# A change to a kernel

A Trainium2 kernel in raw Bass. Each change is traced through the code before it is run; then its result is given, and at the end why.

## The inputs

From the reference program:

~~~python
D_MODEL = 1024
BATCH = 1
SEQ = 512
DEPTH = 1
CHUNK = 64
N_LEFT_CHUNKS = 8
BAND = (N_LEFT_CHUNKS + 1) * CHUNK
D_MIX = D_MODEL
D_ATTN = D_MIX // 2
HEAD_DIM = 64
N_HEADS = D_ATTN // HEAD_DIM
D_POOL = D_MIX - D_ATTN
POOL_WINDOWS = (2, 4, 8, 16)
N_POOL_GROUPS = len(POOL_WINDOWS)
POOL_GROUP_DIM = D_POOL // N_POOL_GROUPS
REL_CLIP = 128
N_REL = 2 * REL_CLIP + 1
D_FF = 2816
D_IN = 3 * D_ATTN + D_POOL
EPS = 1e-6
NEG_INF = -1e30
N_DIFF_HEADS = 4
DIFF_HEAD_DIM = 64
DIFF_V_DIM = 2 * DIFF_HEAD_DIM
DIFF_WIDTH = N_DIFF_HEADS * DIFF_V_DIM
N_MLSTM_HEADS = 4
MLSTM_QK_DIM = 64
MLSTM_V_DIM = 128
MLSTM_WIDTH = N_MLSTM_HEADS * MLSTM_V_DIM
MIX_WIDTH = DIFF_WIDTH + MLSTM_WIDTH
CONV_WIDTH = 4
Q_BLOCK = 128
D_FF_2 = 4 * D_MODEL
ROPE_THETA = 10000.0
IN_WIDTH = sum(IN_SIZES)
IN_OFFSETS = tuple(int(o) for o in np.cumsum(IN_SIZES)[:-1])
CONV_CH = 2 * N_MLSTM_HEADS * MLSTM_QK_DIM
_drawn_inputs = setup_inputs
def setup_inputs(seed=0):
    out = dict(first_inputs(seed))
    for name, value in second_inputs(seed + 1).items():
        if name != "x":
            out[name + "_2"] = value
    return out
def setup_inputs(seed=0):
    import zlib
    import numpy as np
    out = dict(_drawn_inputs(seed))
    spreads = {}
    factors = {'q_norm': 4.405, 'k_norm': 4.821, 'conv_b_2': 8.0, 'b_igate_2': 8.0, 'lambda_k2_2': 6.17}
    for name, (base, spread) in spreads.items():
        noise = np.random.default_rng([zlib.crc32(name.encode()), seed]).standard_normal(out[name].shape)
        drawn = base * np.exp(spread * noise) if base else spread * noise
        out[name] = __import__('jax').numpy.asarray(drawn.astype(out[name].dtype))
    for name, factor in factors.items():
        out[name] = (out[name] * factor).astype(out[name].dtype)
    return out
~~~

## The kernel

This version passes the check below. Parts that the changes do not touch are left out, as marked.

~~~python
from contextlib import ExitStack
import numpy as np
import concourse.bass as bass
from concourse import mybir
ALU = mybir.AluOpType
ACT = mybir.ActivationFunctionType
F32 = mybir.dt.float32
F32R = mybir.dt.float32r
P = 128
S = 512
TT = S // P
D = 1024
# ... lines 13 to 15 left out
N_REL, REL_ROW = 257, 384
# ... lines 17 to 21 left out
MH = 4
# ... lines 23 to 27 left out
RING = 4
# ... lines 29 to 82 left out
                      ("f3_up0", HALF), ("f3_up1", HALF)])
GEN, _ = numbered([("f1", 8), ("m1", 8), ("f2", 8), ("m2", 8), ("f3", 32)])
X_NEW, _ = numbered([("input", 8), ("f2", 8), ("post", 4)])
X_ORDER = (0, 1, 6, 7, 3, 2, 4, 5)
X_TURNED, _ = numbered([("input", 8), ("m2", 8)])
TOKEN_SQ, _ = numbered([("input", 4), ("mix", 8), ("x", 4), ("out", 8)])
TOKEN_STD, _ = numbered([("mix", 4), ("out", 4)])
F3_ORDER = (0, 4, 1, 5, 2, 6, 3, 7)
SQ, _ = numbered([("m1", 8), ("f2", 8), ("m2", 16)])
SPREAD, _ = numbered([("f1", 1), ("m1", 1), ("f2", 1), ("m2", 1)])
NORM = {n: i for i, n in enumerate(["m1", "f2", "m2"])}
GAINS = ["ffn1_norm", "mix_norm", "ffn2_norm", "final_norm", "norm_mix_pre_2", "norm_mlp_pre_2"]
def build(nc, t):
    with ExitStack() as ctx:
        def sb(name, shape, dt=F32, stack=ctx):
            return stack.enter_context(nc.sbuf_tensor(name, shape, dt))
        def sem(name):
            return ctx.enter_context(nc.semaphore(name))
        with ExitStack() as s:
            x = sb("x", [P, DT, S], F32, s)
        x_low = sb("x_low", [P, DT, S], F32R)
        part = []
# ... lines 105 to 111 stand in the diff
            with ExitStack() as s:
                w_raw.append(sb(f"w_raw{r}", [P, 1024], F32, s))
            w_low.append(sb(f"w_low{r}", [P, 1024], F32R))
        w_high = [sb(f"w_high{r}", [P, 1024], F32R) for r in range(RING)]
        const = sb("const", [P, C_ALL])
        gains = sb("gains", [P, len(GAINS), DT])
        ones_r = sb("ones_r", [P, P], F32R)
        rstd = sb("rstd", [P, S])
        sq = sb("sq", [P, 2, S])
        sq_sum = sb("sq_sum", [P, 2, S])
        std_col = sb("std_col", [P, 2 * TT])
        r_col = sb("r_col", [P, 4 * TT])
        eps_col = sb("eps_col", [P, 1])
        head_std = sb("head_std", [P, TT * 2 * HEADS])
        head_rstd = sb("head_rstd", [P, TT * 2 * HEADS])
        mix_ss = sb("mix_ss", [P, 2, TT])
        mix_std = sb("mix_std", [P, TT])
        mix_r = sb("mix_r", [P, TT])
        pre_ss = sb("pre_ss", [P, TT])
        pre_q = sb("pre_q", [P, 2, TT])
        out_ss = sb("out_ss", [P, 2, TT])
        out_std = sb("out_std", [P, TT])
# ... lines 134 to 172 left out
        with ExitStack() as s:
# ... lines 174 to 187 left out
            with ExitStack() as s2:
# ... lines 189 to 195 left out
                c_acc = sb("c_acc", [P, 4, S], F32, s2)
# ... lines 197 to 204 left out
        x_tok = over[2][:, 0:8, :].rearrange("p a b -> p (a b)").rearrange("p (t d) -> p t d", t=TT)
        qk_raw = over[2][:, 8:16, :]
        by_token = lambda a: a.rearrange("p a b -> p (a b)").rearrange("p (t d) -> p t d", t=TT)
        mixed = by_token(over[2][:, 0:8, :])
        x_turn = by_token(over[2][:, 8:16, :])
# ... lines 210 to 216 left out
            return bank[(2, 4, 6, 4)[t] + n // 4][:, n % 4 * P:(n % 4 + 1) * P]
        def f3_half(t, c):
            return over[1][:, (12 if c else 4) + t, :]
        def f3_out(t, c):
            return over[1][:, (8 if c else 0) + t, :]
        def f3_in(k):
            return (part[1][:, k, :], part[1][:, 8 + k, :]) if k < 4 else (f3_rest[:, k - 4, :], f3_rest[:, k, :])
        def out2_bank(c, t):
            return bank[(6, 7, 1, 0)[t] if c else t]
        def f3_bank(c, t):
            return bank[(RES["f3_dn0"] + t) % BANKS if c else 4 + t]
        o_diff = over[1][:, 4:8, :]
        mqk_raw = x[:, 0:4, :]
        gate_o = x[:, 0:4, :]
        mv_raw = x[:, 4:8, :]
        plain = over[2][:, 8:13, :].rearrange("p a b -> p (a b)").rearrange("p (b n) -> p b n", n=P)
        def pool_bank(j):
            return bank[3 + j]
        def plain_unit(c, q):
            first, step = (15 - 5 * q, 6) if c else (q + 1, 5)
            return plain[:, first:first + step * q + 1:step, :]
# ... lines 238 to 243 stand in the diff
        def num_bank(h, j):
            return (6, 7, 1)[(2 * h + j // 2) % 3]
        bank = [ctx.enter_context(nc.psum_tensor(f"bank{i}", [P, S], F32)) for i in range(8)]
        landed = [sem(f"landed{r}") for r in range(RING)]
        x_in = [sem(f"x_in{c}") for c in range(4)]
        ident_in, const_in = sem("ident_in"), sem("const_in")
        small_in, rel_in = sem("small_in"), sem("rel_in")
        bias_in = [sem(f"bias_in{n}") for n in range(4)]
        rel_padded, rel_stored, rel_repeated, bias_cleared = sem("rel_padded"), sem("rel_stored"), sem("rel_repeated"), sem("bias_cleared")
        consts_made, small_made = sem("consts_made"), sem("small_made")
        w_hi, w_lo, w_used = sem("w_hi"), sem("w_lo"), sem("w_used")
        acc_ready, acc_free = sem("acc_ready"), sem("acc_free")
        x_new, xt_hi, xt_lo = sem("x_new"), sem("xt_hi"), sem("xt_lo")
        sq_ready, sq_added = sem("sq_ready"), sem("sq_added")
        stat_ready, std_ready, rcol_ready, recip_ready = sem("stat_ready"), sem("std_ready"), sem("rcol_ready"), sem("recip_ready")
        bc_ready, rstd_ready = sem("bc_ready"), sem("rstd_ready")
        z_ready, s_ready, t_ready, hid_hi, hid_done = sem("z_ready"), sem("s_ready"), sem("t_ready"), sem("hid_hi"), sem("hid_done")
        ev_hi = sem("ev_hi")
        v1 = sem("dve_step")
        pool_step = sem("pool_step")
        gate_in, gain_in, lam_made, lam_summed = sem("gate_in"), sem("gain_in"), sem("lam_products_ready"), sem("lam_summed")
# ... lines 265 to 275 left out
        def split3(pe, out, a_hi, a_lo, b_hi, b_lo, start, stop, new_block=False):
            mm = pe.matmul(out, a_hi, b_hi, start=start, stop=False)
            if new_block:
                mm.then_inc(w_used, 1)
            pe.matmul(out, a_hi, b_lo, start=False, stop=False)
            return pe.matmul(out, a_lo, b_hi, start=False, stop=stop)
# ... lines 282 to 356 left out
        h_turned, h_rows_hi, h_rows_lo = sem("head_rstd_turned"), sem("head_rows_hi"), sem("head_rows_lo")
        e_rturned, e_rows_hi, e_rows_lo = sem("d_rstd_turned"), sem("d_rows_hi"), sem("d_rows_lo")
        select_made, select4_made = sem("head_select_made"), sem("select4_made")
        a_score, a_biased, a_exp, a_turned, a_thi, a_tlo, a_weighed, a_ohi, a_olo = (sem(n) for n in (
            "scores_ready", "scores_biased", "exp_ready", "probs_turned", "turned_hi",
            "turned_lo", "values_weighed", "head_out_hi", "head_out_lo"))
        a_recip, a_spread, a_spread_out, a_normed = sem("sums_inverted"), sem("inverses_spread"), sem("inverses_copied"), sem("head_out_normed")
        far_copied = sem("far_copied")
        pool_done, pd_hi, pd_lo = sem("pooled"), sem("pooled_hi"), sem("pooled_lo")
        x_scaled = sem("x_scaled")
        g_abs, g_exp, g_ln, g_rows, g_turn, g_cols = (sem(n) for n in (
            "gate_abs", "gate_exp", "gate_ln", "gate_rows_ready", "gate_turned", "gate_cols_ready"))
        rope_in_sem = sem("rope_tables_in")
        rows_filled = sem("rows_filled")
        tables_scaled = sem("rope_tables_scaled")
        r_perm, r_cos = [sem("rope_swapped0"), sem("rope_swapped1")], sem("rope_cos_ready")
        r_full = sem("rope_ready")
        e_score, e_biased, e_exp, e_prob, e_turned, e_kept, e_out, e_sq, e_copied, e_stat, e_var, e_std, e_rec, e_bc, e_full, e_hi, e_lo = (
            sem("d_" + n) for n in ("scores_ready", "scores_masked", "exp_ready", "probs_ready", "probs_turned",
                                    "turned_kept", "out_ready", "sq_ready", "out_copied", "stat_added",
                                    "variance_ready", "std_ready", "rstd_ready", "bc_ready", "normed", "normed_hi", "normed_lo"))
# ... lines 378 to 383 stand in the diff
                                    "normed", "normed_hi", "normed_lo"))
        block = ctx.enter_context(nc.Block())
        @block.sync
        def _(sp):
            sp.dma_start(const[:, 0:P], t["const"][:, 0:P]).then_inc(ident_in, 16)
            for c in range(4):
                cols = slice(2 * P * c, 2 * P * (c + 1))
                sp.dma_start(x_tok[:, :, cols], t["x"][0].rearrange("(t p) d -> p t d", p=P)[:, :, cols]).then_inc(x_in[c], 16)
                if c == 0:
                    fetch(sp, 0, w_dram["ffn1_w_gate"][:, :, 0:P])
            fetch(sp, 1, w_dram["ffn1_w_up"][:, :, 0:P])
            sp_up(sp, "f1_up0", ("ffn1_w_gate", "ffn1_w_up"), 0, HALF)
            sp_down(sp, "f1_dn0", "ffn1_w_down", 0, HALF)
            sp_up(sp, "f1_up1", ("ffn1_w_gate", "ffn1_w_up"), HALF, FT - HALF)
            sp_down(sp, "f1_dn1", "ffn1_w_down", HALF, FT - HALF)
            sp_cols(sp, "qk", "w_in", 8, 0)
            sp_rows(sp, "v", "w_in", S * 2)
            for j in range(4):
                fetch(sp, BLK["u"] + j, w_dram["w_in"][:, :, 3 * S + (3 - j) * P:3 * S + (4 - j) * P])
            fetch(sp, BLK["poolw"], t["pool_w"][0].rearrange("g c d -> c g d"))
            sp_cols(sp, "out1", "w_out", 8, 0)
# ... lines 405 to 456 left out
        def _(act):
            def load(dst, src):
                SMALL.append(1)
# ... lines 460 to 488 left out
            def split_hi(b, it=None, step=0):
# ... lines 490 to 500 left out
                for piece in block_parts(b, it):
                    last = act.copy(piece(w_high[b % RING]), piece(w_raw[b % RING]))
                last.then_inc(w_hi, 1)
            def residual(sqk, n, g, dst):
                act.activation(dst[:, n, :], x[:, n, :], ACT.Identity, scale=gains[:, g, n:n + 1]).then_inc(xt_hi, 1)
                if sqk is not None:
                    square(sqk + n, x[:, n, :])
            def square(i, src, scale=1.0):
                if i >= 2:
                    act.wait_ge(sq_added, i - 1)
                act.activation(sq[:, i % 2, :], src, ACT.Square, scale=scale).then_inc(sq_ready, 1)
            def norm_std(name):
# ... lines 513 to 517 left out
                act.activation(std_col[:, 0:TT], bank[4][:, 0:TT], ACT.Sqrt, scale=1.0 / D, bias=eps_col[:]).then_inc(std_ready, 1)
# ... lines 519 to 567 left out
            act.activation(mix_std[:, 0:1], eps_col[:], ACT.Identity, scale=1.0).then_inc(ev_hi, 1)
            act.wait_ge(gain_in, 16)
            for n in range(DT):
                act.wait_ge(x_turned, X_TURNED["input"] + n + 1)
                act.activation(part[0][:, n, :], x_bank(n)[:], ACT.Identity, scale=gains[:, 0, n:n + 1]).then_inc(xt_hi, 1)
# ... lines 573 to 575 left out
            for t_ in range(TT):
                act.wait_ge(token_sq, TOKEN_SQ["input"] + t_)
                act.activation(square_row, x_tok[:, t_, :], ACT.Square, scale=float(D) ** -0.5,
# ... lines 579 to 583 left out
            def ffn(f, hid):
# ... lines 585 to 587 left out
                def each(n):
# ... lines 589 to 595 left out
                    else:
                        act.activation(x[:, n, :], y_tmp[:, n % 2, :], ACT.Identity, scale=gains[:, 3, n:n + 1]).then_inc(x_new, 1)
# ... lines 598 to 629 left out
            act.activation(head_std[:], bank[4][:, 0:TT * 2 * HEADS], ACT.Sqrt, scale=1.0 / 64, bias=eps_col[:]).then_inc(h_std, 1)
# ... lines 631 to 636 left out
            def a_expo(u):
# ... lines 638 to 641 left out
                act.activation(a_p[:, u % 3, 0:n], a_s[:, u % 2, 0:n], ACT.Exp, scale=-1.0,
# ... lines 643 to 667 left out
            for w in range(2 * HEADS):
# ... lines 669 to 679 left out
                if w in (5, 8, 12):
                    pooled_hi((5, 8, 12).index(w))
                if w in (1, 4, 8, 12):
                    split_hi(BLK["u"] + (1, 4, 8, 12).index(w) + AHEAD)
            def pool_out_hi(j):
                g = 3 - j
                act.wait_ge(acc_ready, RES["poolw"] + j + 1)
                act.activation(part[1][:, 4 + j, :], pool_bank(j)[:], ACT.Identity, scale=pool_gain[:, g:g + 1]).then_inc(ev_hi, 1)
# ... lines 688 to 703 left out
            def x_copy(g):
                t_, half = divmod(g, 2)
                act.wait_ge(x_turned, X_TURNED["m2"] + g + 1)
                act.activation(x_turn[:, t_, half * S:(half + 1) * S], bank[4 + half][:], ACT.Identity,
                               scale=r_col[:, t_:t_ + 1]).then_inc(x_kept, 1)
# ... lines 709 to 717 left out
            act.activation(std_col[:, TT:2 * TT], r_col[:, 3 * TT:4 * TT], ACT.Sqrt, scale=1.0 / D, bias=eps_col[:]).then_inc(std_ready, 1)
# ... lines 719 to 722 left out
            act.activation(scan[:, 2, 0:S], scan[:, 2, 0:S], ACT.Exp, scale=-1.0).then_inc(g_exp, 1)
            act.wait_ge(g_exp, 1)
            act.activation(scan[:, 2, 0:S], scan[:, 2, 0:S], ACT.Ln, bias=1.0).then_inc(g_ln, 1)
            def rope_in(i):
# ... lines 727 to 729 left out
                act.activation(rope_y[:, i % 4, :], bank[(RES["dqk"] + i) % BANKS][:], ACT.Copy,
                               scale=-0.125 if i < 4 else 1.0).then_inc(acc_free, 1)
# ... lines 732 to 744 left out
            for i in range(TT):
                act.wait_ge(acc_ready, RES["dv"] + i + 1)
                act.activation(over[2][:, i, :], bank[(RES["dv"] + i) % BANKS][:], ACT.Identity,
                               scale=r_col[:, TT + i:TT + i + 1]).then_inc(acc_free, 1)
            def d_expo(u):
                n = (u // 2 % TT + 1) * P
                act.wait_ge(e_biased, u + 1)
                if u >= 6:
                    act.wait_ge(e_turned, u // 2 - 2)
                act.activation(d_p[:, u % 6, 0:n], d_s[:, u % 2, 0:n], ACT.Exp, scale=-1.0,
                               bias=d_min[:, u:u + 1], accum_out=d_sum[:, u:u + 1]).then_inc(e_exp, 1)
            def d_square(h):
                act.wait_ge(e_out, h + 1)
                if h >= 2:
                    act.wait_ge(e_stat, h - 1)
                act.activation(sq[:, h % 2, :], bank[h % 2][:], ACT.Square).then_inc(e_sq, 1)
                act.copy(o_diff[:, h, :], bank[h % 2][:]).then_inc(e_copied, 1)
            def value_raw(k):
                act.wait_ge(acc_ready, RES["mv"] + k + 1)
                act.activation(mv_raw[:, k, :], bank[3][:], ACT.Identity, scale=r_col[:, TT + k:TT + k + 1]).then_inc(acc_free, 1)
            def m_expo(u):
                h, k = divmod(u, TT)
                act.wait_ge(m_diag, h + 1)
                if u >= 3:
                    act.wait_ge(m_prod, u - 2)
                last = act.activation(m_e[:, u % 3, 0:P], m_dm[:, h % 2, k, :], ACT.Exp, bias=a_col[:, k, h:h + 1])
                if k < TT - 1:
                    last = act.activation(m_e[:, u % 3, P:S - k * P], bank[0][:, (k + 1) * P:], ACT.Exp, bias=a_col[:, k, h:h + 1])
# ... lines 773 to 780 stand in the diff
                act.wait_ge(acc_free, RES["mv"] + k + 1)
                act.copy(mv_plain[:, k, :, 0:P], mv_raw[:, k, :].rearrange("p (h c) -> p h c", h=MH)).then_inc(mv_ready, 1)
            act.wait_ge(x_spilled, 16 * TT)
            for w in range(4 * DH + 8):
                if w in (0, 2, 4, 6, 8):
                    split_hi(BLK["mqk"] + w // 2 + AHEAD)
                if w in (11, 13, 15, 19):
                    value_raw((11, 13, 15, 19).index(w))
                if w < 4 * DH:
                    d_expo(2 * w)
                    d_expo(2 * w + 1)
                if w == 9:
                    split_hi(BLK["mv"] + 3)
                if 2 <= w < 4 * DH + 2:
                    d_keep_turned(w - 2)
# ... lines 796 to 803 stand in the diff
                    split_hi(BLK["mo"])
                if w == 21:
                    split_hi(BLK["mo"] + 1)
                if w == 22:
                    m_expo(0)
                if w >= 11 and (w - 11) % TT == 0:
                    d_square((w - 11) // TT)
            value_copy(0)
            value_copy(1)
            def m_squares(h, half):
                act.wait_ge(m_ncp, 2 * h + half + 1)
                for j in (2 * half, 2 * half + 1):
                    i = TT * h + j
                    if i >= 8:
                        act.wait_ge(m_nsq, i - 7)
                    act.activation(m_sqs[:, i % 8, :], m_num[:, h, half, j % 2 * MV:j % 2 * MV + P], ACT.Square, scale=float(P) ** -0.5,
                                   accum_out=m_ss[:, i:i + 1]).then_inc(m_nsq, 1)
            def gate_tanh(i):
                act.wait_ge(acc_free, RES["mo"] + i + 1)
                act.activation(gate_o[:, i, :], gate_o[:, i, :], ACT.Tanh, scale=0.5).then_inc(mo_tanh, 1)
            def d_normed_hi(h):
                act.wait_ge(e_full, h + 1)
                act.copy(part[1][:, 4 + h, :], d_full[:, h % 2, :]).then_inc(e_hi, 1)
            for u in range(MH * TT + 5):
# ... lines 828 to 837 left out
                if u in (2, 6, 9, 12, 15):
                    split_hi(BLK["mo"] + 2 + (2, 6, 9, 12, 15).index(u))
# ... lines 840 to 847 left out
            for h in range(MH):
                act.wait_ge(m_norm, h + 1)
                act.activation(part[0][:, h, :], m_full[:, h % 2, :], ACT.Identity, scale=mlstm_gain[:, h:h + 1]).then_inc(m_hi, 1)
# ... lines 851 to 854 left out
            def mix_square(c, t_):
# ... lines 856 to 858 left out
                act.activation(sq[:, t_ % 2, :], out2_bank(c, t_)[:], ACT.Square, scale=float(D) ** -0.5,
# ... lines 860 to 864 left out
            def mix_hi(t_):
                for i, n in enumerate(F3_ORDER):
# ... lines 867 to 870 left out
                    act.activation(f3_in(n)[0][:, t_ * P:(t_ + 1) * P], turn_bank(t_, n),
                                   ACT.Identity, scale=gains[:, 5, n:n + 1]).then_inc(xt_hi, 1)
            def x_square(t_):
                act.wait_ge(x_new, X_NEW["post"] + t_ + 1)
                act.wait_ge(token_sq, TOKEN_SQ["x"] + t_)
                act.activation(square_row, x_rows[:, t_, :], ACT.Square, scale=float(D) ** -0.5,
# ... lines 877 to 905 left out
            def out_square(c, t_):
                act.wait_ge(o_sum, TT * c + t_ + 1)
                act.wait_ge(token_sq, TOKEN_SQ["out"] + max(TT * c + t_ - 1, 0))
                act.activation(sq[:, t_ % 2, :], f3_half(t_, c), ACT.Square, scale=float(D) ** -0.5,
# ... lines 910 to 918 left out
            for t_ in range(TT):
                out_square(1, t_)
                act.wait_ge(token_sq, TOKEN_SQ["out"] + TT + t_ + 1)
                act.activation(out_std[:, t_:t_ + 1], out_ss[:, 1, t_:t_ + 1], ACT.Sqrt, scale=pre_q[:, 1, t_:t_ + 1],
                               bias=out_ss[:, 0, t_:t_ + 1]).then_inc(token_std, 1)
        @block.vector
        def _(dve):
# ... lines 926 to 930 left out
            def split_lo(b, it=None, step=0):
# ... lines 932 to 937 left out
                for piece in block_parts(b, it):
                    last = dve.tensor_tensor(piece(w_low[b % RING]), piece(w_raw[b % RING]), piece(w_high[b % RING]).bitcast(F32),
                                             ALU.subtract)
                last.then_inc(w_lo, 1)
# ... lines 942 to 944 left out
            def residual_lo(gen, n, g, dst):
                dve.wait_ge(xt_hi, GEN[gen] + n + 1)
                dve.scalar_tensor_tensor(dst[:, 8 + n, :], x[:, n, :], gains[:, g, n:n + 1], dst[:, n, :].bitcast(F32),
                                         ALU.mult, ALU.subtract).then_inc(xt_lo, 1)
# ... lines 949 to 956 left out
            def up(name, dst, gated, head=None):
                per = 2 if gated else 4
                tiles = FT - HALF if (gated and name.endswith("1")) else HALF
                def turn(it):
                    for j in range(per):
# ... lines 962 to 988 left out
                        dve.tensor_tensor(low_of(dst, place, idx, it), ff_t[:, j % 2, :], place.bitcast(F32), ALU.subtract).then_inc(hid_done, 1)
# ... lines 990 to 1012 left out
            for n in range(DT):
                dve.wait_ge(xt_hi, GEN["f1"] + n + 1)
                dve.scalar_tensor_tensor(part[0][:, 8 + n, :], x_bank(n)[:], gains[:, 0, n:n + 1], part[0][:, n, :].bitcast(F32),
                                         ALU.mult, ALU.subtract).then_inc(xt_lo, 1)
# ... lines 1017 to 1024 left out
            def pad_rows():
# ... lines 1026 to 1030 left out
                last = rel_rows[:, N_REL - 1:N_REL].copy()
                backwards = bass.AP(last.tensor, last.offset, [list(last.ap[0]), [-1, N_REL]])
                dve.tensor_scalar(rel_back[:, REL_ROW - N_REL:], backwards, far[:], -1.0, ALU.subtract, ALU.mult).then_inc(rel_padded, 1)
# ... lines 1034 to 1037 left out
            def small_products():
                dve.wait_ge(small_in, 16 * len(SMALL))
                for i in range(2):
                    last = dve.tensor_tensor(lam_pr[0:64, i:i + 1], lam_in[0:64, 2 * i:2 * i + 1],
                                             lam_in[0:64, 2 * i + 1:2 * i + 2], ALU.mult)
                last.then_inc(lam_made, 1)
# ... lines 1044 to 1046 left out
            def lam_finish():
                dve.wait_ge(ev_hi, 3)
                link(dve.tensor_tensor(neg_lam[:], lam_ex[:, 1:2], lam_ex[:, 0:1], ALU.subtract))
# ... lines 1050 to 1085 left out
            dve.tensor_tensor(head_rows[32:32 + 2 * HEADS, :], bank[5][0:2 * HEADS, :], head_rows[0:2 * HEADS, :].bitcast(F32),
                              ALU.subtract).then_inc(h_rows_lo, 1)
            for i in range(8):
# ... lines 1089 to 1091 left out
                dve.scalar_tensor_tensor(over[1][:, i, :], qk_raw[:, i, :], qk_gain[:, i // 4:i // 4 + 1],
                                         bank[6 + i % 2][:], ALU.mult, ALU.mult).then_inc(qk_full_ready, 1)
            for i in range(TT):
                acc = result(RES["v"] + i)
                dve.tensor_scalar(over[2][:, i, :], acc[:], r_col[:, i:i + 1], None, ALU.mult).then_inc(acc_free, 1)
            def a_min_of(u):
# ... lines 1098 to 1104 left out
                dve.tensor_tensor_reduce(out=a_s[:, u % 2, 0:n], in0=bank[4 + u % 2][:, 0:n],
                                         in1=bias[:, h % 4, S - n:S], scale=1.0, scalar=3e38, op0=ALU.add,
# ... lines 1107 to 1123 left out
            def a_pair_lo(p):
                dve.wait_ge(a_ohi, p + 1)
                dve.tensor_tensor(part[1][:, 8 + p, :], a_full[:, p % 2, :], part[1][:, p, :].bitcast(F32), ALU.subtract).then_inc(a_olo, 1)
            def pooled_lo(j):
                dve.wait_ge(pd_hi, j + 1)
                dve.tensor_tensor(part[1][:, 12 + j, :], u_pad[:, 3 - j, PAD:], part[1][:, 4 + j, :].bitcast(F32),
                                  ALU.subtract).then_inc(pd_lo, 1)
# ... lines 1131 to 1134 left out
            for w in range(2 * HEADS):
# ... lines 1136 to 1150 left out
                if w in (5, 8, 12):
                    pooled_lo((5, 8, 12).index(w))
                if w in (1, 4, 8, 12):
                    split_lo(BLK["u"] + (1, 4, 8, 12).index(w) + AHEAD)
            def pool_out_lo(j):
# ... lines 1156 to 1158 left out
                dve.scalar_tensor_tensor(part[1][:, 12 + j, :], pool_bank(j)[:], pool_gain[:, g:g + 1], part[1][:, 4 + j, :].bitcast(F32),
                                         ALU.mult, ALU.subtract).then_inc(acc_free, 1)
# ... lines 1161 to 1199 left out
            def gate_rows(part_):
                if part_ == 0:
                    dve.wait_ge(g_ln, 1)
                    dve.wait_ge(rows_filled, 1)
                    link(dve.tensor_tensor(logf, logf, scan[:, 2, :], ALU.subtract))
                    link(dve.tensor_tensor_scan(f_sum, logf, const[0:MH, C_SEL4:C_SEL4 + S], 0.0, ALU.add, ALU.min))
                if part_ == 1:
                    link(dve.scalar_tensor_tensor(a_row, i_raw, gate_b[0:MH, 0:1], f_sum, ALU.add, ALU.subtract))
                    link(dve.tensor_tensor_scan(m_row, a_row, a_row, 0.0, ALU.max, ALU.max))
                if part_ == 2:
                    link(dve.tensor_scalar(max_rows[0:MH, :], m_row, -1.0, None, ALU.mult))
                    link(dve.scalar_tensor_tensor(max_rows[32:32 + MH, :], m_row, -1.0, max_rows[0:MH, :].bitcast(F32), ALU.mult, ALU.subtract))
# ... lines 1212 to 1218 left out
            def rope_sum(i):
                dve.wait_ge(r_perm[i % 2], 64 * (i // 2 + 1))
                link(dve.tensor_tensor(rope_w[:, i % 2, :], rope_w[:, i % 2, :], const[:, C_SIN:C_SIN + S], ALU.mult))
                dve.wait_ge(r_cos, i + 1)
                dve.tensor_tensor(over[1][:, i, :], rope_c[:, i % 2, :], rope_w[:, i % 2, :], ALU.add).then_inc(r_full, 1)
# ... lines 1224 to 1239 left out
            def d_min_of(u):
                n = (u // 2 % TT + 1) * P
                dve.wait_ge(e_score, u + 1)
                if u >= 2:
                    dve.wait_ge(e_exp, u - 1)
                dve.tensor_tensor_reduce(out=d_s[:, u % 2, 0:n], in0=bank[4 + u % 2][:, 0:n],
                                         in1=d_mask[:, S - n:S], scale=1.0, scalar=3e38, op0=ALU.add,
# ... lines 1247 to 1255 left out
            def convolve(i):
                o, y = c_acc[:, i, :], mqk_raw[:, i, :]
                link(dve.tensor_scalar(o, y, conv_w[:, CONV - 1, i:i + 1], conv_b[:, i:i + 1], ALU.mult, ALU.add))
                for back in range(1, CONV):
                    ins = dve.scalar_tensor_tensor(o[:, back:], y[:, 0:S - back], conv_w[:, CONV - 1 - back, i:i + 1], o[:, back:], ALU.mult, ALU.add)
                    if back < CONV - 1:
                        link(ins)
                ins.then_inc(c_sum, 1)
            def m_diag_of(h):
                dve.wait_ge(m_bc, h + 1)
                if h >= 2:
                    dve.wait_ge(m_exp, TT * (h - 1))
                dve.tensor_tensor(m_dm[:, h % 2, :, :], bank[0][:].rearrange("p (k n) -> p k n", n=P),
                                  const[:, C_MASKT:C_MASKT + P].rearrange("p (a n) -> p a n", a=1).broadcast_to([P, TT, P]),
                                  ALU.add).then_inc(m_diag, 1)
            def m_weigh(u):
                n = S - u % TT * P
                dve.wait_ge(m_exp, u + 1)
                dve.wait_ge(m_score, u + 1)
                if u >= WSLOTS:
                    dve.wait_ge(m_pv, (u - WSLOTS) // TT * TT + TT)
                dve.tensor_tensor(weight_of(u), m_e[:, u % 3, 0:n], bank[4 + u % 2][:, 0:n], ALU.mult).then_inc(m_prod, 1)
            def m_copy(h, half):
                dve.wait_ge(m_pv, TT * h + 2 * half + 2)
                dve.tensor_copy(m_num[:, h, half, :], bank[num_bank(h, 2 * half)][:, 0:2 * MV]).then_inc(m_ncp, 1)
            def conv_silu(i):
# ... lines 1282 to 1290 stand in the diff
                    d_min_of(2 * w)
                    d_min_of(2 * w + 1)
                if w in (0, 2, 4, 6, 8):
                    split_lo(BLK["mqk"] + w // 2 + AHEAD)
                if 1 <= w <= 4 * DH:
                    d_combine(w - 1)
                if w == 9:
                    split_lo(BLK["mv"] + 3)
                if w in (1, 3, 5, 7):
                    i = w // 2
                    dve.wait_ge(acc_ready, RES["mqk"] + i + 1)
                    dve.tensor_tensor(mqk_raw[:, i, :], bank[3][:], rstd[:], ALU.mult).then_inc(acc_free, 1)
                if w in (2, 4, 6, 8):
                    dve.wait_ge(acc_free, RES["mqk"] + w // 2)
# ... lines 1305 to 1312 stand in the diff
                if w == 22:
                    split_lo(BLK["mo"] + 1)
            dve.wait_ge(e_out, DH)
            dve.memset(mv_plain[:, :, :, P:MV], 1.0).then_inc(mv_ready, 1)
            def d_normed(h):
                dve.wait_ge(e_bc, h + 1)
                if h >= 2:
                    dve.wait_ge(e_lo, h - 1)
                dve.scalar_tensor_tensor(d_full[:, h % 2, :], o_diff[:, h, :], diff_gain[:], bank[2][:],
                                         ALU.mult, ALU.mult).then_inc(e_full, 1)
            def d_normed_lo(h):
                dve.wait_ge(e_hi, h + 1)
                dve.tensor_tensor(part[1][:, 12 + h, :], d_full[:, h % 2, :], part[1][:, 4 + h, :].bitcast(F32),
                                  ALU.subtract).then_inc(e_lo, 1)
            for u in range(MH * TT + 4):
                if u in (4, 8, 12, 16):
                    i = u // 4 - 1
                    dve.wait_ge(acc_ready, RES["mo"] + i + 1)
                    dve.tensor_tensor(gate_o[:, i, :], bank[3][:], rstd[:], ALU.mult).then_inc(acc_free, 1)
                if u + 1 < MH * TT and u % TT == TT - 1:
                    m_diag_of(u // TT + 1)
                if u < MH * TT:
# ... lines 1335 to 1345 left out
                if u == 5:
                    dve.wait_ge(e_rows_hi, 1)
                    dve.tensor_tensor(rstd_rows[32:32 + MH, :], bank[2][0:MH, :], rstd_rows[0:MH, :].bitcast(F32), ALU.subtract).then_inc(e_rows_lo, 1)
# ... lines 1349 to 1381 left out
            def m_gated_lo(h):
                dve.wait_ge(m_hi, h + 1)
                dve.scalar_tensor_tensor(part[0][:, 8 + h, :], m_full[:, h % 2, :], mlstm_gain[:, h:h + 1],
                                         part[0][:, h, :].bitcast(F32), ALU.mult, ALU.subtract).then_inc(m_lo, 1)
# ... lines 1386 to 1407 left out
            def mix_lo(t_):
                for i, n in enumerate(F3_ORDER):
                    dve.wait_ge(xt_hi, GEN["f3"] + DT * t_ + i + 1)
                    dve.scalar_tensor_tensor(f3_in(n)[1][:, t_ * P:(t_ + 1) * P], turn_bank(t_, n),
                                             gains[:, 5, n:n + 1], f3_in(n)[0][:, t_ * P:(t_ + 1) * P].bitcast(F32),
                                             ALU.mult, ALU.subtract).then_inc(xt_lo, 1)
# ... lines 1414 to 1474 left out
        def _(pool):
# ... lines 1476 to 1493 left out
            for j in range(4):
                g = 3 - j
                pool.wait_ge(acc_free, RES["u"] + j + 1)
                pool.wait_ge(pads_zero, 1)
                src = u_pad[:, g, :]
                for k in range(g + 1):
                    dst = win[:, k % 2, :]
                    link(pool.tensor_tensor(dst[:, PAD:], src[:, PAD:], src[:, PAD - 2 ** k:PAD - 2 ** k + S], ALU.add))
                    src = dst
                link(pool.tensor_tensor(src[:, PAD:2 * PAD], src[:, PAD:2 * PAD], const[:, C_POOL + 16 * g:C_POOL + 16 * (g + 1)], ALU.mult))
                link(pool.tensor_scalar(src[:, PAD:], src[:, PAD:], 0.5 ** (g + 1), None, ALU.mult))
                pool.tensor_tensor(u_pad[:, g, PAD:], src[:, PAD:], u_pad[:, g, PAD:], ALU.subtract).then_inc(pool_done, 1)
                pool.wait_ge(pool_done, j + 1)
            sum_squares("f2")
            pool.wait_ge(stat_ready, NORM["m2"])
            for n in range(DT):
                for which in range(2):
                    add_square(SQ["m2"] + 2 * n + which, which, n == 0)
            pool.wait_ge(tables_scaled, 1)
            for i in range(8):
                pool.wait_ge(acc_free, RES["dqk"] + i + 1)
# ... lines 1515 to 1520 stand in the diff
                return part[region][:, k, :], part[region][:, 8 + k, :]
            def finish(mm):
                mm.then_inc(acc_ready, 1)
            def norm_stat(name, sums=1):
                pe.wait_ge(sq_added, SQ[name] + DT * sums)
                for s_ in range(sums):
                    for i in range(TT):
                        mm = pe.matmul(bank[4][:, s_ * TT + i:s_ * TT + i + 1], sq_sum[:, s_, i * P:(i + 1) * P],
                                       const[:, C_ONES:C_ONES + 1], start=True, stop=True)
                mm.then_inc(stat_ready, 1)
            def norm_spread(name):
                n = SPREAD[name]
                col = TT if name == "m2" else 0
                pe.wait_ge(recip_ready, n + 1)
                if n > 0:
                    pe.wait_ge(rstd_ready, n)
                else:
                    pe.wait_ge(x_new, X_NEW["input"] + X_ORDER.index(3) + 1)
                for i in range(TT):
                    mm = pe.matmul(bank[5][:, i * P:(i + 1) * P], r_col[:, col + i:col + i + 1].broadcast_to([P, P]), CI(C_IDENT),
                                   start=True, stop=True)
                mm.then_inc(bc_ready, 1)
            def tile(b, r, src, k0=0, nk=8, skip=0, start=True, stop=True, need=None, m=P, order=None):
                hi, lo = w_tiles(b)
                for at, k in enumerate(order or range(nk)):
# ... lines 1546 to 1548 left out
                    mm = split3(pe, bank[r % BANKS][0:m, :], hi[:, skip + k, 0:m], lo[:, skip + k, 0:m], x_hi, x_lo,
                                start and at == 0, stop and at == nk - 1, at == 0)
                return mm
            def side_by_side(name, tiles, k, src, need=None, very_first=False):
# ... lines 1553 to 1555 left out
                for j in range(tiles):
# ... lines 1557 to 1562 left out
                    mm = split3(pe, bank[r % BANKS][:], hi[:, k, :], lo[:, k, :], x_hi, x_lo, k == 0, k == DT - 1, new)
                    if k == DT - 1:
                        finish(mm)
            def up(name, src, gated, gen=None, after=(), done=0):
                tiles = 2 * (FT - HALF if name.endswith("1") else HALF) if gated else HALF
                def turn(it):
# ... lines 1569 to 1574 left out
                    for q in range(side, RING):
# ... lines 1576 to 1578 left out
                        if it is None and BLK[name] == 0 and q >= 2:
                            pe.wait_ge(x_new, X_NEW["input"] + (X_ORDER.index(6) + 1 if q == 2 else DT))
# ... lines 1581 to 1613 left out
            def values(name, region, after=None):
                for j in range(4):
# ... lines 1616 to 1618 left out
                    for kk in range(2):
                        k = 2 * j + kk
                        x_hi, x_lo = parts(region, k)
                        for i in range(TT):
                            if k == 0:
                                free_bank(pe, RES[name] + i)
                            mm = split3(pe, bank[(RES[name] + i) % BANKS][:], x_hi[:, i * P:(i + 1) * P], x_lo[:, i * P:(i + 1) * P],
# ... lines 1626 to 1650 left out
            def ffn(f, region, hid):
                src = lambda k: parts(region, k)
# ... lines 1653 to 1692 left out
            def side_steps(name, first, last, src, out=3):
                for step in range(first, last):
# ... lines 1695 to 1702 left out
                    mm = split3(pe, bank[out][:], hi[:, k, :], lo[:, k, :], x_hi, x_lo, k == 0, k == DT - 1, k == 0)
                    if k == DT - 1:
                        finish(mm)
            def a_scores(w):
                p, q = divmod(w, TT)
                n = (q + 1) * P
                for c in range(2):
# ... lines 1710 to 1713 left out
                    rows_ = slice(64 * c, 64 * c + 64)
                    pe.matmul(bank[4 + c][:, 0:n], over[1][rows_, p, q * P:(q + 1) * P], over[1][rows_, 4 + p, 0:n],
                              start=True, stop=True).then_inc(a_score, 1)
            def a_weigh(p, k):
# ... lines 1718 to 1722 left out
                for c in range(2):
                    pe.matmul(bank[p % 2][64 * c:64 * (c + 1), k * P:], over[2][:, k, P * p + 64 * c:P * p + 64 * (c + 1)],
                              plain_keys(c, k), start=k == 0, stop=k == TT - 1).then_inc(a_weighed, 1)
            def a_weigh_cols(p, q0, q1):
# ... lines 1727 to 1730 left out
                for k in range(q1):
                    for c in range(2):
                        mm = pe.matmul(bank[p % 2][64 * c:64 * (c + 1), max(k, q0) * P:q1 * P],
                                       over[2][:, k, P * p + 64 * c:P * p + 64 * (c + 1)], plain_keys(c, k, max(k, q0), q1),
# ... lines 1735 to 1737 left out
            def pool_product(j):
# ... lines 1739 to 1748 left out
                finish(split3(pe, pool_bank(j)[:], hi[:, g, :], lo[:, g, :], part[1][:, 4 + j, :], part[1][:, 12 + j, :], True, True, j == 0))
# ... lines 1750 to 1779 left out
            def d_weigh(h, k):
# ... lines 1781 to 1784 left out
                mm = pe.matmul(bank[h % 2][:, k * P:], over[2][:, k, P * h:P * (h + 1)], plain_keys(h % 2, k), start=k == 0, stop=k == TT - 1)
# ... lines 1786 to 1852 left out
            def d_scores(u):
                w, c = divmod(u, 2)
                h, q = divmod(w, TT)
                n, rows_ = (q + 1) * P, slice(64 * c, 64 * c + 64)
                if u >= 2:
                    pe.wait_ge(e_biased, u - 1)
                pe.matmul(bank[4 + u % 2][:, 0:n], over[1][rows_, h, q * P:(q + 1) * P], over[1][rows_, 4 + h, 0:n],
                          start=True, stop=True).then_inc(e_score, 1)
            def head_sums(dst, h, squares):
                for t_ in range(TT):
                    mm = pe.matmul(dst[:, MH * t_ + h:MH * t_ + h + 1], squares[:, t_ * P:(t_ + 1) * P], const[:, C_ONES:C_ONES + 1],
                                   start=True, stop=True)
                return mm
            def spread4(dst, h, rows):
                return pe.matmul(dst[:], select4[:, P * h:P * (h + 1)], rows[:], start=True, stop=True)
            def d_stat(h):
                pe.wait_ge(e_sq, h + 1)
                head_sums(bank[2], h, sq[:, h % 2, :]).then_inc(e_stat, 1)
            def m_spread_max(h):
                if h == 0:
                    pe.wait_ge(e_copied, 3)
                else:
                    pe.wait_ge(m_exp, TT * h)
# ... lines 1876 to 1892 stand in the diff
                if h == 0:
                    pe.wait_ge(mv_ready, j + 2)
                if j % 2 == 0:
                    half = 2 * h + j // 2
                    if half == 2:
                        pe.wait_ge(e_copied, DH)
                    if half >= 3:
                        pe.wait_ge(m_ncp, half - 2)
                out = bank[num_bank(h, j)][:, j % 2 * MV:(j % 2 + 1) * MV]
                for k in range(j + 1):
                    cols = slice((j - k) * P, (j - k + 1) * P)
                    mm = pe.matmul(out, weight_of(TT * h + k)[:, cols], mv_plain[:, k, h, :], start=(k == 0), stop=(k == j))
                mm.then_inc(m_pv, 1)
            def side_values(name, first, last, region):
                for step in range(first, last):
                    i, k = divmod(step, DT)
                    j, kk = divmod(k, 2)
                    if k == 0:
                        pe.wait_ge(acc_free, RES[name] + i)
                    if i == 0 and kk == 0:
                        block_ready(pe, BLK[name] + j)
                    hi, lo = w_tiles(BLK[name] + j, S)
                    x_hi, x_lo = parts(region, k)
                    mm = split3(pe, bank[3][:], x_hi[:, i * P:(i + 1) * P], x_lo[:, i * P:(i + 1) * P], hi[:, kk, :], lo[:, kk, :],
# ... lines 1917 to 1979 left out
            def out2_step(c, t_, k, new):
                hi, lo = w_tiles(BLK["out2"] + 4 * c + k // 2, S)
                m_hi, m_lo_ = mix2(k)
                cols = slice(t_ * P, (t_ + 1) * P)
                mm = split3(pe, out2_bank(c, t_)[:], m_hi[:, cols], m_lo_[:, cols], hi[:, k % 2, :], lo[:, k % 2, :],
# ... lines 1985 to 2038 left out
            def up_half(q, half, x_ready):
                hi, lo = w_tiles(BLK["f3_up0"] + q)
                out = bank[(RES["f3_up0"] + q) % BANKS]
                cols = slice(2 * P * half, 2 * P * (half + 1))
                for at, k in enumerate(F3_ORDER):
# ... lines 2044 to 2046 left out
                    mm = split3(pe, out[:, cols], hi[:, k, :], lo[:, k, :], x_hi[:, cols], x_lo[:, cols],
# ... lines 2048 to 2058 left out
            def token_step(name, c, t_, k, new):
                hi, lo = w_tiles(BLK[name] + 8 * c + k // 2, S)
                cols = slice(t_ * P, (t_ + 1) * P)
                mm = split3(pe, f3_bank(c, t_)[:], part[0][:, k, cols], part[2][:, k, cols], hi[:, k % 2, :], lo[:, k % 2, :],
# ... lines 2063 to 2065 left out
            def token_down(name, c, hid, last):
                for k in range(last):
# ... lines 2068 to 2110 left out
~~~

## The check

Each version is built for the chip and then run in the instruction-level simulator with its race detector on. The run must end, and the outputs must be finite and agree with the reference within bounds. A version can fail by a data race, a semaphore race, a deadlock, NaN or inf, wrong values, a read of memory that it has not written, or a refusal by the build. The simulator fills memory that was never written with NaN and refuses most reads of bytes that still belong to an earlier tile. The race detector takes semaphore waits and drains, with what follows from them, as order. Queue order serves between TensorE's matmuls and transposes, except in the row-tile case below; on another engine it does not order a compute instruction's write after an earlier compute instruction's read, whatever the distance. It also counts as data races, when nothing orders them, two engines on one PSUM bank and 32-partition quadrant, reads included; two matmuls from different row tiles of one tiling mode into one bank and quadrant; and two Pool instructions in which different Q7 cores both read or both write the same 16 partitions, the cores being counted from each operand's start partition. A wait on an engine's compute instruction covers its earlier compute instructions. Most reads of SBUF or PSUM bytes last written under another tensor's name are refused, padding included.

## Change 1, to the kernel above

~~~diff
--- before.py
+++ after.py
@@ -105,7 +105,7 @@
         over = []
         for r in range(3):
             with ExitStack() as s:
-                over.append(sb(f"region{r}_f32", [P, 16, S], F32, s))
+                over.append(sb(f"region{r}_f32", [P, 16 if r < 2 else 18, S], F32, s))
             part.append(sb(f"region{r}", [P, 16 if r < 2 else 18, S], F32R))
         w_raw, w_low = [], []
         for r in range(RING):
@@ -238,6 +238,14 @@
         def plain_keys(c, k, q0=None, q1=TT):
             first = (5 * (3 - k) if c else 6 * k + 1) - k
             return plain[:, first + (k if q0 is None else q0):first + q1, :].rearrange("p b n -> p (b n)")
+        KEY_TILES = ((0, 64), (64, 0))
+        def m_keys(h):
+            return part[1][:, 8 + h, :]
+        def m_queries(h):
+            return part[1][:, h, :]
+        def m_queries_low(h):
+            return part[2][:, (5, 6, 7, 16)[h], :]
+        CONV_ORDER = (0, 2, 1, 3)
         mv_plain = over[2][:].rearrange("p a b -> p (a b)")[:, 0:TT * MH * MV].rearrange("p (k h c) -> p k h c", k=TT, h=MH)
         def weight_of(u):
             return over[2][:, 8 + u % WSLOTS, 0:S - u % TT * P]
@@ -378,6 +386,7 @@
         c_sum, c_tanh, c_act, c_hi, c_lo, mo_tanh = (sem(n) for n in (
             "conv_ready", "conv_tanh", "conv_silu", "conv_hi", "conv_lo", "gate_o_tanh"))
         mv_ready = sem("mv_ready")
+        m_padded = sem("m_query_pads_zero")
         m_bc, m_score, m_diag, m_exp, m_prod, m_pv, m_floor, m_nsq, m_ncp, m_var, m_std, m_scaled, m_turned, m_norm, m_hi, m_lo = (
             sem("m_" + n) for n in ("rows_spread", "scores_ready", "diag_ready", "exp_ready", "weights_ready", "values_added", "floor_ready", "num_sq_ready",
                                     "num_copied", "variance_ready", "std_ready", "num_scaled", "num_turned",
@@ -773,8 +782,16 @@
                 last.then_inc(m_exp, 1)
             def conv_hi(i):
                 act.wait_ge(c_act, i + 1)
-                act.wait_ge(e_score, 8 * (i + 1))
-                act.activation(part[1][:, 8 + i, :], c_acc[:, i, :], ACT.Copy, scale=0.0625 if i < 2 else 0.5).then_inc(c_hi, 1)
+                if i < 2:
+                    act.wait_ge(e_score, 8 * (2 * i + 2))
+                for c in range(2):
+                    h, home = 2 * (i % 2) + c, slice(64 * c, 64 * c + 64)
+                    if i < 2:
+                        for r0 in KEY_TILES[c]:
+                            last = act.activation(m_queries(h)[r0:r0 + 64, :], c_acc[home, i, :], ACT.Copy, scale=0.0625)
+                    else:
+                        last = act.activation(m_keys(h)[home, :], c_acc[home, i, :], ACT.Copy, scale=0.5)
+                last.then_inc(c_hi, 1)
             def value_copy(k):
                 if k == 0:
                     act.wait_ge(e_out, DH)
@@ -796,8 +813,8 @@
                 if 10 <= w < 14:
                     act.wait_ge(c_sum, w - 9)
                     act.activation(mqk_raw[:, w - 10, :], c_acc[:, w - 10, :], ACT.Tanh, scale=0.5).then_inc(c_tanh, 1)
-                if w in (13, 14, 15, 17):
-                    conv_hi((13, 14, 15, 17).index(w))
+                if w in (13, 15, 17, 18):
+                    conv_hi(CONV_ORDER[(13, 15, 17, 18).index(w)])
                 if w == 20:
                     act.wait_ge(g_cols, 1)
                     act.activation(floor_col[:], comb_col, ACT.Exp, scale=-1.0).then_inc(m_floor, 1)
@@ -1282,9 +1299,14 @@
                 dve.wait_ge(c_tanh, i + 1)
                 dve.scalar_tensor_tensor(c_acc[:, i, :], mqk_raw[:, i, :], 1.0, c_acc[:, i, :], ALU.add, ALU.mult).then_inc(c_act, 1)
             def conv_lo(i):
-                dve.wait_ge(c_hi, i + 1)
-                dve.scalar_tensor_tensor(part[1][:, i, :], c_acc[:, i, :], 0.0625 if i < 2 else 0.5,
-                                         part[1][:, 8 + i, :].bitcast(F32), ALU.mult, ALU.subtract).then_inc(c_lo, 1)
+                dve.wait_ge(c_hi, CONV_ORDER.index(i) + 1)
+                for c in range(2):
+                    h, home, other = 2 * (i % 2) + c, slice(64 * c, 64 * c + 64), slice(64 - 64 * c, 128 - 64 * c)
+                    high = (m_queries(h) if i < 2 else m_keys(h))[home, :]
+                    low = m_queries_low(h)[home, :] if i < 2 else m_keys(h)[other, :]
+                    last = dve.scalar_tensor_tensor(low, c_acc[home, i, :], 0.0625 if i < 2 else 0.5, high.bitcast(F32),
+                                                    ALU.mult, ALU.subtract)
+                last.then_inc(c_lo, 1)
             dve.wait_ge(x_turned, X_TURNED["m2"] + 2 * TT)
             for w in range(4 * DH + 8):
                 if w < 4 * DH:
@@ -1305,8 +1327,8 @@
                     convolve(w // 2 - 1)
                 if 11 <= w < 15:
                     conv_silu(w - 11)
-                if w in (15, 16, 17, 18):
-                    conv_lo(w - 15)
+                if w in (15, 16, 18, 19):
+                    conv_lo(CONV_ORDER[(15, 16, 18, 19).index(w)])
                 if w == 21:
                     m_diag_of(0)
                     split_lo(BLK["mo"])
@@ -1515,6 +1537,12 @@
                 if i >= 2:
                     pool.wait_ge(r_full, i - 1)
                 pool.tensor_tensor(rope_c[:, i % 2, :], rope_y[:, i % 4, :], const[:, C_COS:C_COS + S], ALU.mult).then_inc(r_cos, 1)
+            pool.wait_ge(r_cos, 8)
+            for h in range(MH):
+                r0 = KEY_TILES[h % 2][1]
+                if h >= 1:
+                    pool.wait_ge(m_padded, h)
+                pool.memset(m_queries_low(h)[r0:r0 + 64, :].bitcast(F32), 0.0).then_inc(m_padded, 1)
         @block.tensor
         def _(pe):
             def parts(region, k):
@@ -1876,17 +1904,17 @@
                 spread4(bank[0], h, max_rows).then_inc(m_bc, 1)
             def m_scores(u):
                 h, k = divmod(u, TT)
-                rows_ = slice(64 * (h % 2), 64 * (h % 2) + 64)
-                qt, kt = h // 2, 2 + h // 2
                 if u == 0:
                     pe.wait_ge(e_biased, 8 * DH)
-                    pe.wait_ge(c_lo, 3)
+                    pe.wait_ge(m_padded, MH)
+                    pe.wait_ge(c_lo, 2)
                 if u == 2 * TT:
                     pe.wait_ge(c_lo, 4)
                 if u >= 2:
                     pe.wait_ge(m_prod, u - 1)
-                split3(pe, bank[4 + u % 2][:, 0:S - k * P], part[1][rows_, 8 + kt, k * P:(k + 1) * P], part[1][rows_, kt, k * P:(k + 1) * P],
-                       part[1][rows_, 8 + qt, k * P:], part[1][rows_, qt, k * P:], True, True).then_inc(m_score, 1)
+                out, keys = bank[4 + u % 2][:, 0:S - k * P], m_keys(h)[:, k * P:(k + 1) * P]
+                pe.matmul(out, keys, m_queries(h)[:, k * P:], start=True, stop=False)
+                pe.matmul(out, keys, m_queries_low(h)[:, k * P:], start=False, stop=True).then_inc(m_score, 1)
             def m_values(u):
                 h, j = divmod(u, TT)
                 pe.wait_ge(m_prod, u + 1)
~~~

### Trace

1. The diff, hunk by hunk.
- `over[2]` grows from 16 to 18 slots, the shape that `part[2]` already has.
- New views: `m_keys(h)` is `part[1]` slot 8+h, `m_queries(h)` is `part[1]` slot h, and `m_queries_low(h)` is `part[2]` slot 5, 6, 7 or 16. `CONV_ORDER` is (0, 2, 1, 3).
- New semaphore `m_padded`.
- `conv_hi` writes 64-partition pieces, and its `e_score` wait changes.
- `conv_hi` trips move to w = 13, 15, 17, 18.
- `conv_lo` writes the low parts into the new views.
- `conv_lo` trips move to w = 15, 16, 18, 19.
- Pool gains four memsets after the rope loop.
- `m_scores` becomes two 128-row matmuls with new waits.

2. Space. `over[r]` is released by `with ExitStack() as s` before `part[r]` is allocated, and the kernel uses the two as an F32 and an F32R name for one region. `part[2]` already had 18 slots, so nothing grows.

3. Are the new operands of `conv_lo` legal? For i = 0, c = 0, `c_acc[0:64]` and `high` both start at partition 0; for c = 1 both start at 64. For i = 2, c = 0, the inputs start at 0 and the output `m_keys(0)[other, :]` at 64. The Trainium skill, "VectorE: DVE Perf Modes", says the back end compares the start partitions of the SBUF inputs, and those agree on every trip. The activations in `conv_hi` shift 64 partitions between starts 0 and 64; on that shift the Trainium skill does not say.

4. Is the Pool memset legal? The line is `pool.memset(m_queries_low(h)[r0:r0 + 64, :].bitcast(F32), 0.0)`. The destination is SBUF, so the engine may write it. The bytes belong to the F32R tensor `region2`, are written with dtype F32, and are then read as F32R by `pe.matmul(out, keys, m_queries_low(h)[:, k * P:], ...)`. Every other printed writer of an F32R matmul operand writes it as F32R and uses `bitcast(F32)` only on reads. Whether an F32 write may feed an F32R matmul, the Trainium skill does not say. This stays an open risk of refusal.

5. Counts on `c_hi`, `c_act` and `c_lo`. `c_act` reaches 1 to 4 at DVE trips 11 to 14. ACT runs i = 0, 2, 1, 3 and waits for 1, 3, 2, 4. `conv_lo` waits for `CONV_ORDER.index(i) + 1`, which is 1, 2, 3, 4 in trip order. `c_lo` 2 means i = 0 and 2, which are the queries and keys of heads 0 and 1, waited at u = 0. `c_lo` 4 at u = 8 covers heads 2 and 3. Each semaphore has a single incrementing engine.

6. Overwrite of the attention tiles in `part[1]`. The printed waits `8 * DH` and `e_copied, DH` with four differential heads give DH = 4. `d_scores` reads `over[1]` slots h and 4+h, with 8 increments of `e_score` per head. i = 0 writes slots 0 and 1 after `e_score` 16, which ends head 1. i = 1 writes slots 2 and 3 after 32. Key slots 8 to 11 were all written in the old version too; slots 8 and 9 now follow the wait for 16, and slots 10 and 11 follow the wait for 32, both later than or equal to the old waits of 8, 16, 24 and 32.

7. Can the wait for `e_score` 16 at ACT trip 13 block? Score 16 belongs to w = 7, and `d_expo` of trip 12 has already needed `e_biased` 26. At trip 17 the wait for 32 is implied by `d_expo(31)` at trip 15. DVE trip 15 waits for `c_hi` 1 after `d_min_of(31)`; ACT trip 13 needs only DVE trips up to 13. DVE trip 16 needs ACT trip 15, which needs `e_biased` 32 and `c_act` 3, both given earlier. Trips 18 and 19 need ACT trips 17 and 18. No cycle is visible in the printed lines.

8. Coverage of the matmul operands. `m_queries(h)` gets rows 0:64 and 64:128, both the high part. `m_keys(h)` gets high on `home` and low on `other`. `m_queries_low(h)` gets low on `home`, and the memset starts at `KEY_TILES[h % 2][1]`, which is 64 for even h and 0 for odd h, the opposite half. The first matmul sums k_hi·q_hi + k_lo·q_hi and the second adds k_hi·q_lo + k_lo·0, the three terms of `split3`. All 128 rows are written under the `part` names before `m_padded` 4 and `c_lo` release the reads.

9. Who else holds `part[2]` slots 5, 6, 7 and 16 at that time? The values occupy `over[2]` slots 0 to 3. `plain` spans slots 8 to 12. `mv_plain` covers 16·MV elements; MV is left out, but `2 * MV` fits a bank and the value width plus a ones column is near 130, which ends in slot 4 for any MV up to 160. `weight_of` uses slots from 8; WSLOTS is left out, and slot 16 is clear for up to 8 slots. `part[1]` slots 4 to 7 (`o_diff`) and 12 to 15 are not touched.

10. Is the memset ordered after the earlier readers? `x_turn` lies in slots 8 to 15 and `mixed` in 0 to 7. `parts(region, k)` reads slots k and 8+k of the projection input. ScalarE writes the results of `values` for "dv" to `over[2]` slots 0 to 3, and `value_copy` writes `mv_plain` only after `e_out`, so the projection input is unlikely to be region 2; the mLSTM output going to `part[0]` after the gate projection points to region 0. The calls are left out. `pool.wait_ge(r_cos, 8)` follows `acc_free` at `RES["dqk"] + 8`, so all "dqk" projections, and the second feed-forward block whose output they need, are complete. The location of `rope_y`, `rope_w` and `d_p` is left out; they appear under their own names.

11. Pool neighbours. The first memset follows `pool.wait_ge(r_cos, 8)`, a wait on the preceding multiply. Each later one waits for `m_padded` h, so no two Pool instructions overlap. The DVE writes in `conv_lo` touch the other 64 partitions of the same slots, so they share no bytes with the memsets.

12. Neighbours on ACT and DVE. The pieces within one `conv_hi` or `conv_lo` write disjoint bytes, and the increment on the last covers the earlier ones. `high` is read after `c_hi`.

13. Later readers of region 2 under the name `over[2]`. `mixed` must be written before it is read, by lines left out. PSUM banks 4 and 5 keep their waits on `e_biased` and `m_prod`, and the matmuls now use full rows, so no row tiles are mixed.

14. Weighing. Counts, ordering and arithmetic close on printed lines. The riskiest new access is the Pool memset into `part[2]`, closed for ordering by `pool.wait_ge(r_cos, 8)` and `pe.wait_ge(m_padded, MH)`. The largest open risk is a build refusal of the F32 write that feeds an F32R matmul, then an unseen use of slots 5 to 7 or 16. Neither follows from the printed lines, so the version is expected to pass, with narrow confidence.

Verdict before the run: it passes the check (chance of passing: 52 in 100).

### Result

The version passed the check. It also gave the right result on a Trainium2 chip.

## Why change 1 passed

A near version read memory that it had not written, or went out of bounds:

~~~text
RuntimeError: Attempt to read data for sbuf tensor region2 (id: 13) accessed memory that's potentially conflicting with
  - region2_f32 (line 98, 
~~~

From that version to this one:

~~~diff
--- before.py
+++ after.py
@@ -244,6 +244,6 @@
         def m_queries(h):
             return part[1][:, h, :]
-        def m_queries_low(h, t=None):
-            return (part[2] if t is None else t)[:, (5, 6, 7, 16)[h], :]
+        def m_queries_low(h):
+            return part[2][:, (5, 6, 7, 16)[h], :]
         CONV_ORDER = (0, 2, 1, 3)
         mv_plain = over[2][:].rearrange("p a b -> p (a b)")[:, 0:TT * MH * MV].rearrange("p (k h c) -> p k h c", k=TT, h=MH)
@@ -1543,5 +1543,5 @@
                 if h >= 1:
                     pool.wait_ge(m_padded, h)
-                pool.memset(m_queries_low(h, over[2])[r0:r0 + 64, :], 0.0).then_inc(m_padded, 1)
+                pool.memset(m_queries_low(h)[r0:r0 + 64, :].bitcast(F32), 0.0).then_inc(m_padded, 1)
         @block.tensor
         def _(pe):
~~~

The change could most easily have broken on the zero half of `m_queries_low(h)`. `over[2]` (`region2_f32`) and `part[2]` (`region2`) name the same bytes, and the check refuses most reads of bytes last written under another tensor's name. The second matmul reads `m_queries_low(h)[:, k * P:]` over all 128 partitions as `region2`. `conv_lo` writes only the 64 `home` rows under that name, so the other 64 must come from the memset, under that name too.

The line that keeps it right is `pool.memset(m_queries_low(h)[r0:r0 + 64, :].bitcast(F32), 0.0)`: `bitcast` changes the dtype, while the tensor stays `part[2]`. `pe.wait_ge(m_padded, MH)` orders the four memsets before the first read.

The near version wrote the same zeros through `m_queries_low(h, over[2])`. Its message reports a read of `region2` that conflicts with `region2_f32`. The printed part names no instruction; the reader is likely that second matmul, first at h = 0, slot 5, partitions 64 to 127. The deciding rule comes from the check and this message. The bytes addressed are the same in both versions, so the near fault is likely one of the checker only (not run on a chip). The passing version ran correctly on the chip.

The trace in hindsight. Step 8 decided it: all 128 rows are written "under the `part` names" before the reads.

The comparison in step 6 holds: old key slots 8 to 11 were written after 8, 16, 24 and 32, and they now follow 16, 16, 32 and 32.

The result settles step 4 (the F32 memset feeding an F32R matmul built and ran on the chip), step 3 (the 64-partition shift) and the unseen-use doubt. Steps 9, 10 and 13 rested on left-out lines (MV, WSLOTS, the projection region). Step 14 ranked refusal highest and did not name the aliasing risk.

To carry over. Where one SBUF region has an F32 name and an F32R name, check that each new pad or fill is written under the name that the later matmul reads, on every partition that it reads. A `bitcast` of the reader's tensor kept the name here; after a write through the alias, the read was refused.
